# Start-up of a two-layer transformer kernel: input loads reordered under separate semaphores, first norm and weight splits interleaved with the first modulation columns

A Trainium2 kernel in raw Bass, reviewed for correctness before it was run.

## The reference

~~~python
import jax, jax.numpy as jnp
from jax import lax
import numpy as np
D_MODEL = 1024
BATCH = 1
SEQ = 256
DEPTH = 2
HEAD_DIM = 64
BLOCK = 128
SWA_Q_HEADS = 8
SWA_KV_HEADS = 2
SWA_GROUP = SWA_Q_HEADS // SWA_KV_HEADS
SWA_WINDOW = 128
SB_HEADS = 8
ROPE_THETA = 10000.0
SWA_WIDTH = SWA_Q_HEADS * HEAD_DIM
SWA_KV_WIDTH = SWA_KV_HEADS * HEAD_DIM
SB_WIDTH = SB_HEADS * HEAD_DIM
N_BRANCHES = 2
OFF_K_SWA = SWA_WIDTH
OFF_V_SWA = OFF_K_SWA + SWA_KV_WIDTH
OFF_Q_SB = OFF_V_SWA + SWA_KV_WIDTH
OFF_K_SB = OFF_Q_SB + SB_WIDTH
OFF_V_SB = OFF_K_SB + SB_WIDTH
OFF_GATE_SWA = OFF_V_SB + SB_WIDTH
OFF_GATE_SB = OFF_GATE_SWA + D_MODEL
IN_COLS = OFF_GATE_SB + D_MODEL
IN_SPLITS = (OFF_K_SWA, OFF_V_SWA, OFF_Q_SB, OFF_K_SB, OFF_V_SB, OFF_GATE_SWA, OFF_GATE_SB)
PEER_HEADS = 8
PEER_NKEYS = 128
PEER_EXPERTS = PEER_NKEYS * PEER_NKEYS
PEER_TOPK = 16
PEER_QDIM = 256
PEER_HALF = PEER_QDIM // 2
PEER_CHUNK = 128
N_MOD = 6
NORM_EPS = 1e-6
NEG_INF = -1e30
kernel_name = "hybrid_swa_stickbreak_peer_adaln"
def rms_norm(x, g):
    x32 = x.astype(jnp.float32)
    y = x32 * lax.rsqrt(jnp.mean(x32 * x32, axis=-1, keepdims=True) + NORM_EPS)
    return (y * g.astype(jnp.float32)).astype(x.dtype)
def apply_rope(x, positions):
    dh = x.shape[-1]
    half = dh // 2
    inv_freq = jnp.power(ROPE_THETA, -jnp.arange(half, dtype=jnp.float32) * (2.0 / dh))
    ang = positions.astype(jnp.float32)[..., None] * inv_freq
    cos = jnp.cos(ang)[:, :, None, :]
    sin = jnp.sin(ang)[:, :, None, :]
    x32 = x.astype(jnp.float32)
    x1, x2 = x32[..., :half], x32[..., half:]
    return jnp.concatenate([x1 * cos - x2 * sin, x2 * cos + x1 * sin], axis=-1).astype(x.dtype)
def sliding_window_attention(q, k, v, sinks):
    B, S = q.shape[0], q.shape[1]
    nb = S // BLOCK
    qb = q.reshape(B, nb, BLOCK, SWA_KV_HEADS, SWA_GROUP, HEAD_DIM)
    def banded(t):
        tb = t.reshape(B, nb, BLOCK, SWA_KV_HEADS, HEAD_DIM)
        prev = jnp.pad(tb, ((0, 0), (1, 0), (0, 0), (0, 0), (0, 0)))[:, :-1]
        return jnp.concatenate([prev, tb], axis=2)
    kw, vw = banded(k), banded(v)
    scores = jnp.einsum('bnqhgd,bnkhd->bnhgqk', qb, kw).astype(jnp.float32) * (HEAD_DIM ** -0.5)
    qi = jnp.arange(BLOCK)[:, None] + BLOCK
    kj = jnp.arange(2 * BLOCK)[None, :]
    diff = qi - kj
    in_window = (diff >= 0) & (diff < SWA_WINDOW)
    key_abs = jnp.arange(nb)[:, None] * BLOCK - BLOCK + kj
    valid = in_window[None] & (key_abs >= 0)[:, None, :]
    scores = jnp.where(valid[None, :, None, None], scores, NEG_INF)
    sink = jnp.broadcast_to(
        sinks.astype(jnp.float32).reshape(1, 1, SWA_KV_HEADS, SWA_GROUP, 1, 1),
        scores.shape[:-1] + (1,))
    probs = jax.nn.softmax(jnp.concatenate([scores, sink], axis=-1), axis=-1)[..., :-1]
    out = jnp.einsum('bnhgqk,bnkhd->bnqhgd', probs.astype(v.dtype), vw)
    return out.reshape(B, S, SWA_WIDTH)
def stick_breaking_attention(q, k, v):
    B, S = q.shape[0], q.shape[1]
    nb = S // BLOCK
    qb = q.reshape(B, nb, BLOCK, SB_HEADS, HEAD_DIM).transpose(1, 0, 3, 2, 4)
    kt = k.transpose(0, 2, 1, 3)
    vt = v.transpose(0, 2, 1, 3)
    kpos = jnp.arange(S)
    def one_block(args):
        q_blk, blk = args
        z = jnp.einsum('bhqd,bhkd->bhqk', q_blk, kt).astype(jnp.float32) * (HEAD_DIM ** -0.5)
        qpos = blk * BLOCK + jnp.arange(BLOCK)
        strict = kpos[None, :] < qpos[:, None]
        log_1m = jnp.where(strict, jax.nn.log_sigmoid(-z), 0.0)
        between = lax.cumsum(log_1m, axis=3, reverse=True) - log_1m
        attn = jnp.where(strict, jnp.exp(jax.nn.log_sigmoid(z) + between), 0.0)
        return jnp.einsum('bhqk,bhkd->bhqd', attn.astype(vt.dtype), vt)
    out = lax.map(one_block, (qb, jnp.arange(nb)))
    return out.transpose(1, 0, 3, 2, 4).reshape(B, S, SB_WIDTH)
def peer_ffn(h, w_q, sub_keys, u, v):
    B, S, D = h.shape
    q = (h @ w_q).reshape(B, S, PEER_HEADS, 2, PEER_HALF)
    sk = jnp.einsum('bshpd,hpnd->bshpn', q, sub_keys).astype(jnp.float32)
    top_s, top_i = lax.top_k(sk, PEER_TOPK)
    n_cand = PEER_TOPK * PEER_TOPK
    cand_s = (top_s[..., 0, :, None] + top_s[..., 1, None, :]).reshape(B, S, PEER_HEADS, n_cand)
    cand_i = (top_i[..., 0, :, None] * PEER_NKEYS + top_i[..., 1, None, :]).reshape(B, S, PEER_HEADS, n_cand)
    best_s, best_pos = lax.top_k(cand_s, PEER_TOPK)
    expert_idx = jnp.take_along_axis(cand_i, best_pos, axis=-1)
    gates = jax.nn.softmax(best_s, axis=-1)
    n_sel = PEER_HEADS * PEER_TOPK
    nc = (B * S) // PEER_CHUNK
    h_c = h.reshape(nc, PEER_CHUNK, D)
    idx_c = expert_idx.reshape(nc, PEER_CHUNK, n_sel)
    g_c = gates.astype(h.dtype).reshape(nc, PEER_CHUNK, n_sel)
    def chunk(args):
        hc, ic, gc = args
        act = jax.nn.gelu(jnp.einsum('tkd,td->tk', jnp.take(u, ic, axis=0), hc), approximate=False)
        return jnp.einsum('tk,tkd->td', gc * act, jnp.take(v, ic, axis=0))
    return lax.map(chunk, (h_c, idx_c, g_c)).reshape(B, S, D)
def setup_inputs(seed: int = 0) -> dict:
    key = jax.random.key(seed)
    ks = jax.random.split(key, 20)
    f32 = jnp.float32
    d = D_MODEL
    x = jax.random.normal(ks[0], (BATCH, SEQ, d), f32)
    c = jax.random.normal(ks[1], (BATCH, d), f32)
    offsets = jax.random.randint(ks[2], (BATCH, 1), 0, 512, dtype=jnp.int32)
    positions = (offsets + jnp.arange(SEQ, dtype=jnp.int32)[None, :]).astype(jnp.int32)
    ada_w = jax.random.normal(ks[3], (DEPTH, d, N_MOD * d), f32) * d ** -0.5
    ada_b = jax.random.normal(ks[4], (DEPTH, N_MOD * d), f32) * 0.02
    norm1_g = 1.0 + 0.02 * jax.random.normal(ks[5], (DEPTH, d), f32)
    w_in = jax.random.normal(ks[6], (DEPTH, d, IN_COLS), f32) * d ** -0.5
    swa_sinks = jax.random.normal(ks[7], (DEPTH, SWA_Q_HEADS), f32) * 0.5
    w_branch_swa = jax.random.normal(ks[8], (DEPTH, SWA_WIDTH, d), f32) * SWA_WIDTH ** -0.5
    w_branch_sb = jax.random.normal(ks[9], (DEPTH, SB_WIDTH, d), f32) * SB_WIDTH ** -0.5
    w_out = jax.random.normal(ks[10], (DEPTH, d, d), f32) * d ** -0.5
    norm2_g = 1.0 + 0.02 * jax.random.normal(ks[11], (DEPTH, d), f32)
    peer_wq = jax.random.normal(ks[12], (DEPTH, d, PEER_HEADS * PEER_QDIM), f32) * d ** -0.5
    peer_subkeys = jax.random.normal(ks[13], (DEPTH, PEER_HEADS, 2, PEER_NKEYS, PEER_HALF), f32) * PEER_HALF ** -0.5
    peer_u = jax.random.normal(ks[14], (DEPTH, PEER_EXPERTS, d), f32) * d ** -0.5
    peer_v = jax.random.normal(ks[15], (DEPTH, PEER_EXPERTS, d), f32) * PEER_HEADS ** -0.5
    final_g = 1.0 + 0.02 * jax.random.normal(ks[16], (d,), f32)
    return {"x": x, "c": c, "positions": positions, "ada_w": ada_w, "ada_b": ada_b,
            "norm1_g": norm1_g, "w_in": w_in, "swa_sinks": swa_sinks,
            "w_branch_swa": w_branch_swa, "w_branch_sb": w_branch_sb, "w_out": w_out,
            "norm2_g": norm2_g, "peer_wq": peer_wq, "peer_subkeys": peer_subkeys,
            "peer_u": peer_u, "peer_v": peer_v, "final_g": final_g}
def reference(x, c, positions, ada_w, ada_b, norm1_g, w_in, swa_sinks, w_branch_swa, w_branch_sb,
              w_out, norm2_g, peer_wq, peer_subkeys, peer_u, peer_v, final_g):
    B, S = x.shape[0], x.shape[1]
    c_act = jax.nn.silu(c)
    for l in range(DEPTH):
        mod = c_act @ ada_w[l] + ada_b[l]
        shift1, scale1, gate1, shift2, scale2, gate2 = [m[:, None, :] for m in jnp.split(mod, N_MOD, axis=-1)]
        h = rms_norm(x, norm1_g[l]) * (1.0 + scale1) + shift1
        proj = h @ w_in[l]
        q_a, k_a, v_a, q_b, k_b, v_b, g_a, g_b = jnp.split(proj, IN_SPLITS, axis=-1)
        q_a = apply_rope(q_a.reshape(B, S, SWA_Q_HEADS, HEAD_DIM), positions)
        k_a = apply_rope(k_a.reshape(B, S, SWA_KV_HEADS, HEAD_DIM), positions)
        y_a = sliding_window_attention(q_a, k_a, v_a.reshape(B, S, SWA_KV_HEADS, HEAD_DIM), swa_sinks[l])
        y_b = stick_breaking_attention(q_b.reshape(B, S, SB_HEADS, HEAD_DIM),
                                       k_b.reshape(B, S, SB_HEADS, HEAD_DIM),
                                       v_b.reshape(B, S, SB_HEADS, HEAD_DIM))
        merged = (jax.nn.sigmoid(g_a) * (y_a @ w_branch_swa[l])
                  + jax.nn.sigmoid(g_b) * (y_b @ w_branch_sb[l]))
        x = x + gate1 * (merged @ w_out[l])
        h2 = rms_norm(x, norm2_g[l]) * (1.0 + scale2) + shift2
        x = x + gate2 * peer_ffn(h2, peer_wq[l], peer_subkeys[l], peer_u[l], peer_v[l])
    return rms_norm(x, final_g)
_drawn_inputs = setup_inputs
def setup_inputs(seed=0):
    import zlib
    import numpy as np
    out = dict(_drawn_inputs(seed))
    spreads = {}
    factors = {'swa_sinks': 5.8, 'final_g': 2.815}
    for name, (base, spread) in spreads.items():
        noise = np.random.default_rng([zlib.crc32(name.encode()), seed]).standard_normal(out[name].shape)
        drawn = base * np.exp(spread * noise) if base else spread * noise
        out[name] = __import__('jax').numpy.asarray(drawn.astype(out[name].dtype))
    for name, factor in factors.items():
        out[name] = (out[name] * factor).astype(out[name].dtype)
    return out
~~~

## The kernel before

This version passed the check below.

Parts that the change does not touch are left out, as marked.

~~~python
from contextlib import ExitStack
import numpy as np
import concourse.bass as bass
from concourse import mybir
F32 = mybir.dt.float32
F32R = mybir.dt.float32r
BF16 = mybir.dt.bfloat16
I32 = mybir.dt.int32
U32 = mybir.dt.uint32
ACT = mybir.ActivationFunctionType
ALU = mybir.AluOpType
AX = mybir.AxisListType
P = 128
D = 1024
KD = D // P
T = 256
TT = T // P
HD = 64
CH = KD * P
RAW = 4
W = 4
AHEAD = 3
POOL_LOW = 2
N_QA, N_V, N_PAD, N_QB, N_G, N_BR, N_OUT, N_WQ = 5, 5, 2, 8, 16, 8, 8, 16
SPLITS = N_QA + N_V + N_PAD + N_QB + N_G + N_BR + N_OUT + N_WQ
N_ADA, N_ADA1 = 48, 16
N_ADA2 = N_ADA - N_ADA1
ADA_HEADS = N_QA + N_PAD
ADA_STEPS = tuple(range(24))
ADA_BR = (1, 3, 5)
ADA_OUT = ADA_HEADS + len(ADA_STEPS) + len(ADA_BR)
ADA_WQ = (0, 0, 4, 5, 10, 11)
TOPK_WQ = ((1, 0, 0), (2, 0, 1), (3, 0, 2), (3, 0, 3), (6, 1, 0), (7, 1, 1), (8, 1, 2), (9, 1, 3),
           (12, 2, 0), (12, 2, 1), (13, 2, 2), (13, 2, 3))
LOOK = 3
EXP_WQ = 6
SA = 4
AP = 2
AB = SA // AP
M_QA = 0
M_V = M_QA + N_QA
M_PAD = M_V + N_V
M_QB = M_PAD + N_PAD
M_G = M_QB + N_QB
M_BR = M_G + N_G
M_OUT = M_BR + N_BR
M_WQ = M_OUT + N_OUT
assert ADA_OUT + N_OUT + len(ADA_WQ) == N_ADA
assert N_QA == N_V and SPLITS % RAW == 0 and M_G % W == 0
E_QA = 0
E_V = E_QA + N_QA
E_QB = E_V + N_V
E_WQ = E_QB + N_QB + N_G
E_SK = E_WQ + N_WQ
EVACS = E_SK
assert EVACS % 2 == 0
HALF = 64
LAST_HEAD = [5, 6, 7, 8, 10, 12, 14, 16]
UNITS = 16
PICKS = 16
SLOTS = UNITS * PICKS
RING = 14
LATE = 6
RING_BIG = RING - LATE
DIAGS = 8
GROUP = 4
ROW = 2 * D
EXPERTS = 128 * 128
SHORT = [(n, n + 2) for n in range(SLOTS - PICKS, SLOTS - 2, 2)] + [(SLOTS - 2, SLOTS - 1), (SLOTS - 1, SLOTS)]
GROUP_OF = [(n, n + GROUP) for n in range(0, SLOTS - PICKS, GROUP)] + SHORT
GROUPS = len(GROUP_OF)
EARLY = SLOTS // TT + 16
C_ID, C_TRI, C_ROT = 0, 128, 256
C_SWB = 384
C_SBM = C_SWB + 384
C_ONE = C_SBM + P
C_IOTA = C_SBM + T
C_MISC = C_IOTA + 128
NCONST = C_MISC + 4
B_QK = 0
B_VT = B_QK + 13 * T
B_GT = B_VT + TT * 640
B_Y = B_GT + 16 * T
B_MG = B_Y + KD * T
B_AT = B_MG + KD * T
RU = 8
B_SQ = B_GT
B_ADA0 = B_SQ + 8 * T
B_H = B_Y
HB = HALF * T
B_QP = RING_BIG * ROW
QP = 4
B_SKV = B_QP + QP * T
B_Q = B_SKV + 16 * 256
B_SUB = 2 * HB - 16 * P
B_RMS = B_SUB - T
B_ADA = B_RMS - SA * CH
K_CUT, K_VAL, K_CAND, K_CCUT, K_REC, K_BEST8, K_POS = 0, 128, 160, 416, 672, 736, 752
K_BEST = 768
K_RECS = K_BEST + 256
K_PRES = K_RECS + 64
K_EXP = K_PRES + 32
K_SUM = K_EXP + 256
Q_DIAG = B_Q
Q_IDX = Q_DIAG + DIAGS * P
Q_DOT = Q_IDX + SLOTS
Q_ACT = Q_DOT + SLOTS
Q_NEG = Q_ACT + SLOTS
B_TK = Q_NEG + UNITS
B_CACT = max(B_AT + RU * 4 * 384, B_TK + K_SUM + 32)
# ... lines 111 to 113 left out
B_SQT = B_QP
NEG = -1e30
LOWEST = -3.0e38
# ... lines 117 to 119 left out
PI_DOWN = 3.1415925
ROUND = 12582912.0
def constants():
    c = np.zeros((P, NCONST), np.float32)
    a = np.arange(P)
    c[:, C_ID:C_ID + P] = np.eye(P)
    c[:, C_TRI:C_TRI + P] = a[:, None] >= a[None, :]
    for d in range(P):
        lo = d % HD < HD // 2
        c[d + HD // 2 if lo else d - HD // 2, C_ROT + d] = -1.0 if lo else 1.0
    q, k = a[:, None], a[None, :]
    c[:, C_SWB:C_SWB + P] = np.where(k <= q, 0.0, NEG)
    diff = q + P - np.arange(T)[None, :]
    c[:, C_SWB + P:C_SWB + P + T] = np.where((diff >= 0) & (diff < 128), 0.0, NEG)
    c[:, C_SBM:C_SBM + T] = a[:, None] < np.arange(T)[None, :]
    c[:, C_IOTA:C_IOTA + P] = a[None, :]
    half = HD // 2
    inv = np.power(np.float32(10000.0), -np.arange(half, dtype=np.float32) * np.float32(2.0 / HD))
# ... lines 138 to 141 left out
def build(nc, depth, consts, stream, ada, ada_pairs, subkeys, params, xT, cB, pos, final_g, pairs, outT):
    with ExitStack() as ctx:
        def sb(name, shape, dt=F32):
            return ctx.enter_context(nc.sbuf_tensor(name, shape, dt))
        def sem(name):
            return ctx.enter_context(nc.semaphore(name))
        big = sb("big", [P, 2 * HB])
        raw = sb("raw", [P, RAW, CH])
        with nc.sbuf_tensor("wsp", [P, W, 2, CH], F32R) as wsp, nc.sbuf_tensor("hs", [P, 2, KD * T], F32R) as hs:
            pass
        late = sb("late", [P, LATE, ROW])
        x = sb("x", [P, KD * T])
        con = sb("con", [P, NCONST])
        cosT = sb("cosT", [P, T])
        sinT = sb("sinT", [P, T])
        par = sb("par", [P, 72])
        mod = sb("mod", [P, 48])
        modn = sb("modn", [P, N_ADA1])
        gs = sb("gs", [P, 2 * KD])
        fg = sb("fg", [P, KD])
        st = sb("st", [P, 4, 16])
        acc = ctx.enter_context(nc.psum_tensor("acc", [P, 2, 512], F32))
        pg = ctx.enter_context(nc.psum_tensor("pg", [P, 2, 512], F32))
        yac = ctx.enter_context(nc.psum_tensor("yac", [P, 4, 512], F32))
        inputs_in = sem("inputs_in")
        landed = [sem(f"landed{s}") for s in range(RAW)]
        params_in = sem("params_in")
        subkeys_in = sem("subkeys_in")
        first_ada_in = [sem(f"first_ada_in{n}") for n in range(4)]
        ada_in = [sem(f"ada_in{g}") for g in range(AB)]
        vT_done = sem("vT_done")
        vtok_ready = sem("vtok_ready")
        ada_free = sem("ada_free")
        hi_done = sem("hi_done")
        split_done = sem("split_done")
        chunk_done = sem("chunk_done")
        acc_free = sem("acc_free")
        pg_free = sem("pg_free")
        cact_ready = sem("cact_ready")
        angle_done = sem("angle_done")
        rope_table = sem("rope_table")
        mod_ready = sem("mod_ready")
        sq_done = sem("sq_done")
# ... lines 185 to 239 left out
        def adab(g, n=CH):
            return col(B_ADA + g * CH, n)
        def ada_first(a):
            return col(B_MG + a * CH if a < 14 else B_ADA0 + (a - 14) * CH, CH)
        def qk(c):
# ... lines 245 to 258 left out
        class Steps:
            def __init__(self, eng, s):
                self.eng, self.s, self.n = eng, s, 0
            def mark(self, ins):
                self.n += 1
                ins.then_inc(self.s, 1)
            def join(self):
                self.eng.wait_ge(self.s, self.n)
            def link(self, ins):
                self.mark(ins)
                self.join()
            def clear(self):
                if self.n:
                    self.join()
                    self.eng.sem_clear(self.s)
                    self.n = 0
# ... lines 275 to 283 left out
        def raw_landed(eng, L, n, i=0):
            eng.wait_ge(landed[n % RAW], nth(L, SPLITS // RAW * 16, (n // RAW + 1) * 16, i, 16))
        def act_high(act, L, m, i=0):
            raw_landed(act, L, m, i)
            act.wait_ge(chunk_done, nth(L, SPLITS, m + 1, i, 4))
            n = P if M_PAD <= m < M_QB and isinstance(i, int) else CH
            nc.scalar.activation(split(m, 0, 0, n), raw[:, m % RAW, 0:n],
                                 ACT.Copy).then_inc(hi_done, 1)
        def dve_low(dve, L, m, i=0):
            dve.wait_ge(hi_done, nth(L, SPLITS, m + 1, i, 4))
            n = P if M_PAD <= m < M_QB and isinstance(i, int) else CH
            nc.vector.tensor_tensor(split(m, 1, 0, n), raw[:, m % RAW, 0:n],
                                    split(m, 0, 0, n).bitcast(F32),
                                    ALU.subtract).then_inc(split_done, 1)
# ... lines 298 to 301 left out
        TERMS = ((0, 1), (1, 0), (0, 0))
        def product(pe, out, m, k0=0, k1=KD, L=None, source=None):
            mm = None
            for k in range(k0, k1):
                if source is not None:
                    pe.wait_ge(src_done, nth(L, 4 * KD, source * KD + k + 1))
                for n, (a, b) in enumerate(TERMS):
                    mm = pe.matmul(out, split(m, a, k * P, (k + 1) * P), hs[:, b, k * T:(k + 1) * T],
                                   start=(k == k0 and n == 0), stop=(k == k1 - 1 and n == 2))
            return mm
        block = ctx.enter_context(nc.Block())
        @block.sync
        def _(sp):
            sp.dma_start(con[:, :], consts).then_inc(inputs_in, 16)
            sp.dma_start(x[:, :], xT).then_inc(inputs_in, 16)
            sp.dma_start(cact, cB).then_inc(inputs_in, 16)
            sp.dma_start(cosT[:, :].bitcast(I32), pos).then_inc(inputs_in, 16)
            sp.dma_start(fg[:, :], final_g).then_inc(inputs_in, 16)
            def load(n, L, i, per):
                src = stream[nth(L, SPLITS, n, i, per), :, :]
                sp.dma_start(raw[:, n % RAW, :], src).then_inc(landed[n % RAW], 16)
            def load_next(L, n, i=0, per=4):
                sp.wait_ge(split_done, nth(L, SPLITS, n - RAW + 1, i, per))
                load(n, L, i, per)
            for a in range(N_ADA1):
                sp.dma_start(ada_first(a), ada[a, :, :]).then_inc(first_ada_in[a // 4], 16)
                if a % 4 == 3:
                    sp.dma_start(raw[:, a // 4, :], stream[a // 4, :, :]).then_inc(landed[a // 4], 16)
            for L in range(depth):
                if L:
                    sp.wait_ge(topk_done, L * UNITS)
                sp.dma_start(par[:, :], params[L, :, :]).then_inc(
                    params_in, 16)
                sp.dma_start(col(B_SUB, 2 * CH), subkeys[L, :, :]).then_inc(
                    subkeys_in, 16)
                for i in range(SPLITS // 4):
                    for c in range(4):
                        load_next(L, RAW + c, i)
            sp.wait_ge(xn_done, (2 * depth + 1) * KD)
            sp.dma_start(outT, col(B_H, KD * T)).then_inc(out_stored, 16)
            sp.wait_ge(out_stored, 16)
        @block.tensor
        def _(pe):
            pe.sem_inc(chunk_done, W)
            def ssq(norm):
                for k in range(KD):
                    pe.wait_ge(sq_done, norm // 2 * KD + k + 1)
                    mm = pe.matmul(yac[:, 1, 0:T], ones, col(B_SQ + k * T, T),
                                   start=(k == 0), stop=(k == KD - 1))
# ... lines 351 to 361 left out
            def turn(L, t, source):
# ... lines 363 to 370 left out
                if t == 0:
                    mm.then_inc(y0T_done, 1)
            def by_features(L, m, e, i=0, source=None):
                pe.wait_ge(acc_free, nth(L, EVACS, e + 1, i, 4))
                chunk_split(pe, L, m, i)
# ... lines 376 to 474 left out
                    for p in range(2):
                        mm = pe.matmul(out[:, (2 * t + p) * P:(2 * t + p + 1) * P],
                                       col(B_QP + (2 * h + p) % QP * T + t * P, P),
                                       col(B_SUB + (2 * h + p) * P, P), start=True, stop=True)
                mm.then_inc(sk_done, 1)
            def add_pick(L, n):
                t = n // (SLOTS // TT)
                pe.wait_ge(diag_done, nth(L, SLOTS, n + 1))
                for w in range(2):
                    mm = pe.matmul(yac[:, 2 * t + w, :], diag(n), row(n)[:, D + w * 512:D + (w + 1) * 512],
                                   start=(n % (SLOTS // TT) == 0), stop=(n % (SLOTS // TT) == SLOTS // TT - 1))
                mm.then_inc(slot_done, 1)
            pe.wait_ge(inputs_in, 80)
            for L in range(depth):
                if L == 0:
                    ssq(1)
                first_two(L, M_QA, E_QA, 0)
                for c in range(2, N_QA):
                    by_features(L, M_QA + c, E_QA + c)
                for c in range(N_V):
                    by_features(L, M_V + c, E_V + c)
                    rotate(L, c)
                for m in range(M_PAD, M_QB):
                    chunk_split(pe, L, m)
                    pe.matmul(yac[:, 2, 0:2], split(m, 0, 0, P), split(m, 1, 0, 2),
# ... lines 500 to 510 left out
                for i in range(N_BR // 4):
                    for c in range(4):
                        chunk_split(pe, L, M_BR + c, i)
                        pe.wait_ge(pg_free, nth(L, N_BR + N_OUT, c + 1, i, 4))
                        first = None if c else 1
                        product(pe, pg[:, c % 2, 0:T], M_BR + c, 0, 4, L, first)
                        product(pe, pg[:, c % 2, T:2 * T], M_BR + c, 4, 8, L, first).then_inc(chunk_done, 1)
                for i in range(N_OUT // 4):
                    for c in range(4):
                        chunk_split(pe, L, M_OUT + c, i)
                        pe.wait_ge(pg_free, nth(L, N_BR + N_OUT, N_BR + c + 1, i, 4))
                        product(pe, pg[:, c % 2, 0:T], M_OUT + c, L=L,
                                source=None if c else 2).then_inc(chunk_done, 1)
                ssq(nth(L, 2, 2))
                first_two(L, M_WQ, E_WQ, 3)
# ... lines 526 to 544 left out
        def _(act):
# ... lines 546 to 548 left out
            def squares(k0, k1):
                for k in range(k0, k1):
                    nc_act.activation(col(B_SQ + k * T, T), x[:, k * T:(k + 1) * T], ACT.Square).then_inc(sq_done, 1)
            def root(norm):
                if norm % 2 == 0 or norm == 1:
                    act.preload_act_table(ACT.Sqrt)
                act.wait_ge(ssq_done, norm)
                nc_act.activation(rms, yac[:, 1, 0:T], ACT.Sqrt, bias=eps, scale=1.0 / D).then_inc(rms_done, 1)
            def modulated(L, w):
# ... lines 558 to 597 left out
                act.preload_act_table(ACT.Gelu)
            def pick_gelu(L, g):
                act.wait_ge(dot_done, nth(L, GROUPS, g + 1))
                n, end = GROUP_OF[g]
                nc_act.activation(col(Q_ACT + n, end - n), col(Q_DOT + n, end - n),
                                  ACT.Gelu).then_inc(gelu_done, 1)
            def pick_diag(L, g):
                act.wait_ge(weight_done, nth(L, GROUPS, g + 1))
                for n in range(*GROUP_OF[g]):
                    if n >= DIAGS:
                        act.wait_ge(slot_done, nth(L, SLOTS, n - DIAGS + 1))
                    nc_act.activation(diag(n), ident, ACT.Copy, scale=col(Q_ACT + n)).then_inc(diag_done, 1)
            act.wait_ge(inputs_in, 80)
            nc_act.activation(cact, cact, ACT.Silu).then_inc(cact_ready, 1)
            act.wait_ge(angle_done, 1)
            nc_act.activation(sinT[:, :], qk(0), ACT.Sin)
            nc_act.activation(cosT[:, :], qk(1), ACT.Sin).then_inc(rope_table, 1)
            for L in range(depth):
                if L == 0:
                    for m in range(AHEAD):
                        act_high(act, L, m)
                    squares(0, KD)
                root(nth(L, 2, 1))
                act.wait_ge(mod_ready, nth(L, 1, 1))
                modulated(L, 0)
                a.clear()
                for c in range(N_QA):
                    act_high(act, L, M_QA + c + AHEAD)
                    store(L, M_QA + c, E_QA + c, qk(c if c < 4 else 12))
                for c in range(N_V):
                    act_high(act, L, M_V + c + AHEAD)
                    store(L, M_V + c, E_V + c, att(c, 1)[:, 0:T])
                for m in range(M_PAD, M_QB):
                    act_high(act, L, m + AHEAD)
                act.preload_act_table_set("natural_log_exp_and_others")
                for s in range(N_QB + N_G + 1):
                    if s < N_QB + N_G:
                        act_high(act, L, M_QB + s + AHEAD)
                    if 1 <= s:
                        c = s - 1
# ... lines 638 to 643 left out
                for k in range(KD):
# ... lines 645 to 647 left out
                    nc_act.activation(hs[:, 0, k * T:(k + 1) * T], col(B_Y + k * T, T),
                                      ACT.Copy).then_inc(src_hi, 1)
                a.clear()
                act.preload_act_table(ACT.Sigmoid)
                act.wait_ge(acc_free, nth(L, EVACS, E_WQ + 2))
                for i in range(N_BR // 4):
                    for c in range(4):
                        both = col(B_GT, 16 * T).rearrange("p (b c t) -> p b c t", b=2, t=T)[
                            :, :, bass.ds(nth(i, 4, c), 1), :].rearrange("p b c t -> p b (c t)")
                        nc_act.activation(both, both, ACT.Sigmoid).then_inc(sig_done, 1)
                        act_high(act, L, M_BR + c + AHEAD, i)
                chunk_used(act, L, M_BR + N_BR - 1)
                for k in range(KD):
# ... lines 661 to 663 left out
                for c in range(N_OUT):
                    act_high(act, L, M_OUT + c + AHEAD)
                    if c:
                        out_square(L, c - 1)
                out_square(L, N_OUT - 1)
                root(nth(L, 2, 2))
                modulated(L, 1)
                a.clear()
                for c in range(N_WQ):
                    if M_WQ + c + AHEAD < SPLITS:
                        act_high(act, L, M_WQ + c + AHEAD)
                    store(L, M_WQ + c, E_WQ + c, col(B_QP + c % QP * T, T))
                    if c == 1:
# ... lines 677 to 682 left out
                for g in range(GROUPS):
# ... lines 684 to 692 left out
                    if L + 1 < depth and GROUP_OF[g][1] == SLOTS - 6:
                        act.wait_ge(slot_done, nth(L, SLOTS, SLOTS - 8))
                        act_high(act, L + 1, 0)
                        act_high(act, L + 1, 1)
                    if L + 1 < depth and GROUP_OF[g][1] == SLOTS - 4:
                        act.wait_ge(slot_done, nth(L, SLOTS, SLOTS - 7))
                        act_high(act, L + 1, 2)
                    if g % 4 == 0 and g // 4 + 1 < UNITS:
                        pick_exp(L, g // 4 + 1)
                act.preload_act_table(ACT.Sqrt)
                act.wait_ge(slot_done, nth(L, SLOTS, SLOTS))
                nc_act.activation(col(B_YT1, D // 2), yac[:, 2, :], ACT.Copy).then_inc(ytok_taken, 1)
                for w in range(2):
                    act.wait_ge(x1_taken, 2 * L + w + 1)
                    nc_act.activation(col(B_SQT + w * 4 * P, 4 * P).rearrange("p (k t) -> p k t", t=P),
                                      token_half(x[:, :], 1, 4 * w, 4 * w + 4), ACT.Square).then_inc(sq1_done, 1)
                a.clear()
            root(2 * depth + 1)
        @block.vector
        def _(dve):
            v = nc.vector
            d = Steps(dve, dve_step)
            dve.sem_inc(pg_free, 2)
            def normalised(norm, gain, low=None):
                dve.wait_ge(rms_done, norm)
                d.link(v.reciprocal(rms, rms))
                for k in range(KD):
                    v.scalar_tensor_tensor(col(B_H + k * T, T), x[:, k * T:(k + 1) * T], gain[:, k:k + 1], rms,
                                           ALU.mult, ALU.mult).then_inc(xn_done, 1)
                if low:
                    for k in range(KD):
                        low(k)
            def source(L, s, w):
                def low(k):
                    dve.wait_ge(src_hi, nth(L, 4 * KD, s * KD + k + 1))
                    v.scalar_tensor_tensor(hs[:, 1, k * T:(k + 1) * T], col(B_H + k * T, T),
                                           mod[:, 24 * w + k:24 * w + k + 1],
                                           hs[:, 0, k * T:(k + 1) * T].bitcast(F32),
                                           ALU.add, ALU.subtract).then_inc(src_done, 1)
                normalised(nth(L, 2, w + 1), gs[:, w * KD:(w + 1) * KD], low)
            def source_low(L, s, src):
                for k in range(KD):
                    dve.wait_ge(src_hi, nth(L, 4 * KD, s * KD + k + 1))
                    v.tensor_tensor(hs[:, 1, k * T:(k + 1) * T], col(src + k * T, T),
                                    hs[:, 0, k * T:(k + 1) * T].bitcast(F32),
                                    ALU.subtract).then_inc(src_done, 1)
            def ada_column(w, out):
                return v.tensor_tensor_reduce(w, w, cact, 1.0, 0.0, ALU.mult, ALU.add, out)
            def ada_next(L, a):
                dve.wait_ge(ada_in[a // AP % AB], nth(L, N_ADA // SA * 16, (a // SA + 1) * 16))
                out = mod[:, N_ADA1 + a:N_ADA1 + a + 1] if a < N_ADA2 else modn[:, a - N_ADA2:a - N_ADA2 + 1]
                ada_column(adab(a % SA), out).then_inc(ada_free, 1)
            def rope(L, n):
                c = n if n < 4 else 12
                dve.wait_ge(rot_done, nth(L, 5, n + 1))
                r = pg[:, n % 2, 0:T]
                d.mark(v.tensor_tensor(att(n, 0)[:, 0:T], r, sinT[:, :], ALU.mult))
                d.link(v.tensor_tensor(qk(c), qk(c), cosT[:, :], ALU.mult))
                v.tensor_tensor(qk(c), qk(c), att(n, 0)[:, 0:T], ALU.add).then_inc(rope_done, 1)
            def head_d1(L, u):
                dve.wait_ge(sc_done, nth(L, UNITS, u + 1))
                z, s = pg[:, u % 2, 0:384], st[:, u % 4, :]
                if u < 8:
                    d.link(v.scalar_tensor_tensor(att(u, 0), z, HD ** -0.5, con[:, C_SWB:C_SWB + 384],
                                                  ALU.mult, ALU.add))
                    d.mark(v.tensor_reduce(s[:, 0:1], att(u, 0)[:, 0:P], AX.X, ALU.max))
                    d.link(v.tensor_reduce(s[:, 1:2], att(u, 0)[:, P:384], AX.X, ALU.max))
                    v.tensor_scalar(s[:, 2:4], s[:, 0:2], sinks[:, u:u + 1], -1.0, ALU.max,
                                    ALU.mult).then_inc(d1_done, 1)
                else:
                    v.scalar_tensor_tensor(att(u, 0)[:, 0:T], z[:, 0:T], HD ** -0.5,
                                           con[:, C_SBM:C_SBM + T], ALU.mult, ALU.mult)
                    v.scalar_tensor_tensor(att(u, 0)[:, T:384], z[:, T:384], HD ** -0.5,
                                           con[:, C_SBM:C_SBM + P], ALU.mult, ALU.mult).then_inc(d1_done, 1)
            def masked(dst, src):
                v.tensor_tensor(dst[:, 0:T], src[:, 0:T], con[:, C_SBM:C_SBM + T], ALU.mult)
# ... lines 769 to 813 left out
            def topk_record(L, i):
# ... lines 815 to 819 left out
                d.mark(v.tensor_copy(rec, top(K_REC, 64).bitcast(U32)))
                v.tensor_scalar(col(Q_NEG + i), top(K_BEST8, 1), -1.0, None, ALU.mult).then_inc(topk_done, 1)
                d.join()
                eqs = [top(K_CAND, 256).rearrange("p (r a) -> p r a", a=16),
                       top(K_CCUT, 256).rearrange("p (r a) -> p r a", a=16)]
                for p in range(2):
                    d.mark(v.tensor_tensor(eqs[p], rec[:, 32 + 16 * p:48 + 16 * p].unsqueeze(2).to_broadcast(shape),
                                           iota16.unsqueeze(1).to_broadcast(shape), ALU.is_equal))
                d.join()
                for p in range(2):
                    d.mark(v.tensor_tensor(eqs[p], eqs[p], rec[:, 16 * p:16 * p + 16].unsqueeze(1).to_broadcast(shape),
                                           ALU.mult))
                d.join()
                for p in range(2):
                    d.mark(v.tensor_reduce(top(K_PRES + 16 * p, 16), eqs[p], AX.X, ALU.add))
                d.join()
                d.link(v.tensor_scalar(top(K_PRES, 16), top(K_PRES, 16), 128.0, float(L * EXPERTS), ALU.mult, ALU.add))
                d.link(v.tensor_tensor(top(K_PRES, 16), top(K_PRES, 16), top(K_PRES + 16, 16), ALU.add))
# ... lines 838 to 845 left out
            def next_mods(L):
                dve.wait_ge(params_in, nth(L, 16, 16))
                d.link(v.tensor_tensor(mod[:, 0:N_ADA1], modn[:, :], par[:, 0:N_ADA1], ALU.add))
                v.scalar_tensor_tensor(gs[:, 0:KD], mod[:, 8:16], 1.0, par[:, 48:56],
                                       ALU.add, ALU.mult).then_inc(mod_ready, 1)
            def add_half(t, k):
# ... lines 852 to 862 left out
                                                 col(Q_DOT + n))
                ins.then_inc(dot_done, 1)
            def unit_gates(L, u):
                dve.wait_ge(gexp_done, nth(L, UNITS, u + 1))
                d.link(v.reciprocal(top(K_SUM + 16 + u, 1), top(K_SUM + u, 1)))
                d.link(v.tensor_scalar(top(K_EXP + 16 * u, 16), top(K_EXP + 16 * u, 16), top(K_SUM + 16 + u, 1), None,
                                       ALU.mult))
            def pick_weights(L, g):
                dve.wait_ge(gelu_done, nth(L, GROUPS, g + 1))
                n, end = GROUP_OF[g]
                a = col(Q_ACT + n, end - n)
                v.tensor_tensor(a, a, top(K_EXP + n, end - n), ALU.mult).then_inc(weight_done, 1)
            dve.wait_ge(inputs_in, 80)
            ang, cang, turns = qk(0), qk(1), qk(2)
            d.link(v.tensor_copy(cang, cosT[:, :].bitcast(I32)))
            d.link(v.tensor_scalar(ang, cang, invf, None, ALU.mult))
            d.link(v.tensor_scalar(turns, ang, 1.0 / (2 * np.pi), None, ALU.mult))
            d.link(v.tensor_scalar(turns, turns, ROUND, None, ALU.add))
            d.link(v.tensor_scalar(turns, turns, ROUND, None, ALU.subtract))
            for part in (TWO_PI_1, TWO_PI_2, TWO_PI_3):
                d.link(v.scalar_tensor_tensor(ang, turns, -part, ang, ALU.mult, ALU.add))
            d.link(v.tensor_scalar(cang, ang, np.pi / 2, None, ALU.add))
            d.link(v.tensor_scalar(turns, cang, np.pi, -2 * np.pi, ALU.is_gt, ALU.mult))
            d.link(v.tensor_tensor(cang, cang, turns, ALU.add))
            v.tensor_scalar(cang, cang, PI_DOWN, -PI_DOWN, ALU.min, ALU.max)
            v.tensor_scalar(ang, ang, PI_DOWN, -PI_DOWN, ALU.min, ALU.max).then_inc(angle_done, 1)
            dve.wait_ge(rope_table, 1)
            d.clear()
            dve.wait_ge(cact_ready, 1)
            for a in range(N_ADA1):
                dve.wait_ge(first_ada_in[a // 4], 64)
                d.mark(ada_column(ada_first(a), modn[:, a:a + 1]))
            d.clear()
            for L in range(depth):
                if L == 0:
                    for m in range(AHEAD):
                        dve_low(dve, L, m)
                    next_mods(L)
                source(L, 0, 0)
                d.clear()
                for m in range(M_QB):
                    dve_low(dve, L, m + AHEAD)
                    if m < N_QA:
                        ada_next(L, m)
                    elif m < M_PAD:
                        rope(L, m - M_V)
                    else:
                        ada_next(L, N_QA + m - M_PAD)
                for c in (0, 2, 4):
                    n = min(2, N_V - c)
                    dve.wait_ge(vT_done, nth(L, N_V, c + n))
                    dst = col(B_VT, TT * 640).rearrange("p (t f) -> p t f", t=TT)
# ... lines 915 to 918 left out
                for s in range(N_QB + N_G):
                    dve_low(dve, L, M_QB + s + AHEAD)
                    if s in ADA_STEPS:
                        ada_next(L, ADA_HEADS + ADA_STEPS.index(s))
# ... lines 923 to 934 left out
                dve.wait_ge(ada_free, nth(L, N_ADA, 24))
                d.link(v.tensor_tensor(mod[:, N_ADA1:40], mod[:, N_ADA1:40], par[:, N_ADA1:40], ALU.add))
                d.link(v.scalar_tensor_tensor(gs[:, KD:2 * KD], mod[:, 32:40], 1.0, par[:, 56:64],
                                              ALU.add, ALU.mult))
                d.clear()
                for i in range(N_BR // 4):
                    for c in range(4):
                        dve_low(dve, L, M_BR + c + AHEAD, i)
                        if 4 * i + c in ADA_BR:
                            ada_next(L, ADA_HEADS + len(ADA_STEPS) + ADA_BR.index(4 * i + c))
# ... lines 945 to 947 left out
                        gb = big[:, bass.ds(nth(i, 4 * T, B_GT + (8 + c) * T), T)]
                        d.mark(v.tensor_tensor(ga, ga, pg[:, c % 2, 0:T], ALU.mult))
                        d.link(v.tensor_tensor(gb, gb, pg[:, c % 2, T:2 * T], ALU.mult))
                        v.tensor_tensor(big[:, bass.ds(nth(i, 4 * T, B_MG + c * T), T)], ga, gb,
# ... lines 952 to 962 left out
                for c in range(N_WQ):
                    if M_WQ + c + AHEAD < SPLITS:
                        dve_low(dve, L, M_WQ + c + AHEAD)
                    for n, step in enumerate(ADA_WQ):
                        if step == c:
# ... lines 968 to 973 left out
                dve.wait_ge(ada_free, nth(L, N_ADA, N_ADA))
                d.link(v.tensor_tensor(mod[:, 40:48], mod[:, 40:48], par[:, 40:48], ALU.add))
                d.clear()
                for u in range(UNITS):
                    unit_gates(L, u)
                    for q, g in enumerate(g for g in range(GROUPS) if GROUP_OF[g][0] // PICKS == u):
# ... lines 980 to 990 left out
                        if L + 1 < depth:
                            if GROUP_OF[g] == SHORT[0]:
                                next_mods(L + 1)
                            if GROUP_OF[g][1] == SLOTS - 4:
                                dve_low(dve, L + 1, 0)
                                dve_low(dve, L + 1, 1)
                            if GROUP_OF[g][1] == SLOTS - 2:
                                dve_low(dve, L + 1, 2)
                    d.clear()
                dve.wait_ge(slot_done, nth(L, SLOTS, SLOTS))
                v.tensor_copy(col(B_YT1 + D // 2, D // 2), yac[:, 3, :]).then_inc(ytok_taken, 1)
                for w in range(2):
                    dve.wait_ge(yT_done, nth(L, 2, w + 1))
                    for k in range(4 * w, 4 * w + 4):
                        ins = add_half(1, k)
                    ins.then_inc(x1_taken, 1)
                d.clear()
            normalised(2 * depth + 1, fg)
        @block.gpsimd
        def _(pool):
            g = nc.gpsimd
            for L in range(depth):
                def load_ada(a):
                    n = L * N_ADA + a
                    if n >= SA:
                        pool.wait_ge(ada_free, n - SA + AP)
                    pool.dma_start(adab(a % SA, AP * CH), ada_pairs[n // AP, :, :]).then_inc(
                        ada_in[a // AP % AB], 16)
                for a in range(0, N_ADA, AP):
                    load_ada(a)
                def gather(n):
                    if RING_BIG <= n < RING_BIG + W:
                        pool.wait_ge(chunk_done, (L + 1) * SPLITS + n - RING_BIG + 1)
                    if n == RING_BIG + W:
                        pool.wait_ge(h2tok_done, L * TT + TT)
                    if n >= RING:
                        pool.wait_ge(slot_done, L * SLOTS + n - RING + 1)
                    g.indirect_dma_start(row(n), None, pairs,
                                         bass.IndirectOffsetOnAxis(ap=col(Q_IDX + n).bitcast(U32), axis=0)).then_inc(
                        row_in[n % RING], 16)
                for n in range(SLOTS):
                    if n % PICKS == 0:
                        pool.wait_ge(index_done, L * UNITS + n // PICKS + 1)
                    gather(n)
def to_stream(w):
# ... lines 1036 to 1038 left out
def kernel(x, c, positions, ada_w, ada_b, norm1_g, w_in, swa_sinks, w_branch_swa, w_branch_sb,
           w_out, norm2_g, peer_wq, peer_subkeys, peer_u, peer_v, final_g):
    import concourse.bacc as bacc
    from concourse.bass_utils import run_bass_kernel_spmd as run
# ... lines 1043 to 1047 left out
    heads = np.arange(8).reshape(2, 4).T.ravel()
    swa_cols = (heads[:, None] * HD + np.arange(HD)[None, :]).ravel()
    off = np.cumsum([0, 512, 128, 128, 512, 512, 512, 1024, 1024])
    qa, ka, va, qb, kb, vb, ga, gb = [np.arange(off[n], off[n + 1]) for n in range(8)]
# ... lines 1052 to 1054 left out
    def columns(v, n):
        return arr(v).reshape(depth, n, P).transpose(0, 2, 1)
    params = np.zeros((depth, P, 72), f32)
    params[:, :, 0:48] = columns(ada_b, 48)
    params[:, :, 48:56] = columns(norm1_g, KD)
    params[:, :, 56:64] = columns(norm2_g, KD)
    params[:, :, 64:72] = arr(swa_sinks)[:, None, :]
    sub = arr(peer_subkeys).reshape(depth, 2, 8, P, P).transpose(0, 1, 4, 2, 3)
    sub = np.ascontiguousarray(sub.reshape(depth, 2, P, CH).transpose(0, 2, 1, 3)).reshape(depth, P, 2 * CH)
    ada = np.zeros((depth * N_ADA + N_ADA1, P, CH), f32)
    ada[:depth * N_ADA] = ada_w.reshape(depth, D, N_ADA, P).transpose(0, 2, 3, 1).reshape(-1, P, CH)
    whole = np.zeros((depth * SPLITS + RAW, P, CH), f32)
    stream = whole[:depth * SPLITS].reshape(depth, SPLITS, P, CH)
# ... lines 1068 to 1088 left out
    aps = [nc.dram_tensor(k, v.shape, mybir.dt.from_np(v.dtype), kind="ExternalInput").ap()
           for k, v in arrays.items()]
    out = nc.dram_tensor("outT", (P, KD * T), F32, kind="ExternalOutput").ap()
# ... lines 1092 to 1095 left out
~~~

## The change

The change shortens the time before the first projection. The single `inputs_in` semaphore becomes `con_in`, `c_in`, `x_in` and `gain_in`, so PE, ACT and DVE no longer wait for all five inputs at once, and the sixteen first modulation blocks arrive in pairs on eight semaphores, with `x`, `par` and the first weight chunks among them. On the Vector engine the reciprocal of the first norm and the first two low splits move into the modulation loop, so that `normalised` can start as soon as the modulation is known. The Scalar engine does the squares and the root before it splits weights, and the Pool queue holds its prefetch until the first blocks are in.

~~~diff
--- before.py
+++ after.py
@@ -162,13 +162,16 @@
         st = sb("st", [P, 4, 16])
         acc = ctx.enter_context(nc.psum_tensor("acc", [P, 2, 512], F32))
         pg = ctx.enter_context(nc.psum_tensor("pg", [P, 2, 512], F32))
         yac = ctx.enter_context(nc.psum_tensor("yac", [P, 4, 512], F32))
-        inputs_in = sem("inputs_in")
+        con_in = sem("con_in")
+        c_in = sem("c_in")
+        x_in = sem("x_in")
+        gain_in = sem("gain_in")
         landed = [sem(f"landed{s}") for s in range(RAW)]
         params_in = sem("params_in")
         subkeys_in = sem("subkeys_in")
-        first_ada_in = [sem(f"first_ada_in{n}") for n in range(4)]
+        first_ada_in = [sem(f"first_ada_in{n}") for n in range(KD)]
         ada_in = [sem(f"ada_in{g}") for g in range(AB)]
         vT_done = sem("vT_done")
         vtok_ready = sem("vtok_ready")
         ada_free = sem("ada_free")
@@ -311,28 +314,40 @@
             return mm
         block = ctx.enter_context(nc.Block())
         @block.sync
         def _(sp):
-            sp.dma_start(con[:, :], consts).then_inc(inputs_in, 16)
-            sp.dma_start(x[:, :], xT).then_inc(inputs_in, 16)
-            sp.dma_start(cact, cB).then_inc(inputs_in, 16)
-            sp.dma_start(cosT[:, :].bitcast(I32), pos).then_inc(inputs_in, 16)
-            sp.dma_start(fg[:, :], final_g).then_inc(inputs_in, 16)
+            sp.dma_start(cosT[:, :].bitcast(I32), pos).then_inc(con_in, 16)
+            sp.dma_start(con[:, :], consts).then_inc(con_in, 16)
+            sp.dma_start(cact, cB).then_inc(c_in, 16)
             def load(n, L, i, per):
                 src = stream[nth(L, SPLITS, n, i, per), :, :]
                 sp.dma_start(raw[:, n % RAW, :], src).then_inc(landed[n % RAW], 16)
             def load_next(L, n, i=0, per=4):
                 sp.wait_ge(split_done, nth(L, SPLITS, n - RAW + 1, i, per))
                 load(n, L, i, per)
-            for a in range(N_ADA1):
-                sp.dma_start(ada_first(a), ada[a, :, :]).then_inc(first_ada_in[a // 4], 16)
-                if a % 4 == 3:
-                    sp.dma_start(raw[:, a // 4, :], stream[a // 4, :, :]).then_inc(landed[a // 4], 16)
+            def load_first(k):
+                for a in (k, KD + k):
+                    sp.dma_start(ada_first(a), ada[a, :, :]).then_inc(first_ada_in[k], 16)
+            load_first(0)
+            load_first(1)
+            sp.dma_start(x[:, :], xT).then_inc(x_in, 16)
+            sp.dma_start(par[:, :], params[0, :, :]).then_inc(params_in, 16)
+            load_first(2)
+            load_first(3)
+            load(0, 0, 0, 0)
+            load_first(4)
+            load_first(5)
+            load(1, 0, 0, 0)
+            load_first(6)
+            load_first(7)
+            load(2, 0, 0, 0)
+            load(3, 0, 0, 0)
+            sp.dma_start(fg[:, :], final_g).then_inc(gain_in, 16)
             for L in range(depth):
                 if L:
                     sp.wait_ge(topk_done, L * UNITS)
-                sp.dma_start(par[:, :], params[L, :, :]).then_inc(
-                    params_in, 16)
+                    sp.dma_start(par[:, :], params[L, :, :]).then_inc(
+                        params_in, 16)
                 sp.dma_start(col(B_SUB, 2 * CH), subkeys[L, :, :]).then_inc(
                     subkeys_in, 16)
                 for i in range(SPLITS // 4):
                     for c in range(4):
@@ -483,9 +498,9 @@
                 for w in range(2):
                     mm = pe.matmul(yac[:, 2 * t + w, :], diag(n), row(n)[:, D + w * 512:D + (w + 1) * 512],
                                    start=(n % (SLOTS // TT) == 0), stop=(n % (SLOTS // TT) == SLOTS // TT - 1))
                 mm.then_inc(slot_done, 1)
-            pe.wait_ge(inputs_in, 80)
+            pe.wait_ge(con_in, 32)
             for L in range(depth):
                 if L == 0:
                     ssq(1)
                 first_two(L, M_QA, E_QA, 0)
@@ -606,21 +621,25 @@
                 for n in range(*GROUP_OF[g]):
                     if n >= DIAGS:
                         act.wait_ge(slot_done, nth(L, SLOTS, n - DIAGS + 1))
                     nc_act.activation(diag(n), ident, ACT.Copy, scale=col(Q_ACT + n)).then_inc(diag_done, 1)
-            act.wait_ge(inputs_in, 80)
+            act.wait_ge(c_in, 16)
             nc_act.activation(cact, cact, ACT.Silu).then_inc(cact_ready, 1)
             act.wait_ge(angle_done, 1)
             nc_act.activation(sinT[:, :], qk(0), ACT.Sin)
             nc_act.activation(cosT[:, :], qk(1), ACT.Sin).then_inc(rope_table, 1)
             for L in range(depth):
                 if L == 0:
-                    for m in range(AHEAD):
-                        act_high(act, L, m)
+                    act.wait_ge(x_in, 16)
                     squares(0, KD)
                 root(nth(L, 2, 1))
+                if L == 0:
+                    act_high(act, L, 0)
+                    act_high(act, L, 1)
                 act.wait_ge(mod_ready, nth(L, 1, 1))
                 modulated(L, 0)
+                if L == 0:
+                    act_high(act, L, 2)
                 a.clear()
                 for c in range(N_QA):
                     act_high(act, L, M_QA + c + AHEAD)
                     store(L, M_QA + c, E_QA + c, qk(c if c < 4 else 12))
@@ -712,11 +731,14 @@
         def _(dve):
             v = nc.vector
             d = Steps(dve, dve_step)
             dve.sem_inc(pg_free, 2)
-            def normalised(norm, gain, low=None):
+            def inverse(norm):
                 dve.wait_ge(rms_done, norm)
                 d.link(v.reciprocal(rms, rms))
+            def normalised(norm, gain, low=None):
+                if norm > 1:
+                    inverse(norm)
                 for k in range(KD):
                     v.scalar_tensor_tensor(col(B_H + k * T, T), x[:, k * T:(k + 1) * T], gain[:, k:k + 1], rms,
                                            ALU.mult, ALU.mult).then_inc(xn_done, 1)
                 if low:
@@ -871,9 +893,9 @@
                 dve.wait_ge(gelu_done, nth(L, GROUPS, g + 1))
                 n, end = GROUP_OF[g]
                 a = col(Q_ACT + n, end - n)
                 v.tensor_tensor(a, a, top(K_EXP + n, end - n), ALU.mult).then_inc(weight_done, 1)
-            dve.wait_ge(inputs_in, 80)
+            dve.wait_ge(con_in, 32)
             ang, cang, turns = qk(0), qk(1), qk(2)
             d.link(v.tensor_copy(cang, cosT[:, :].bitcast(I32)))
             d.link(v.tensor_scalar(ang, cang, invf, None, ALU.mult))
             d.link(v.tensor_scalar(turns, ang, 1.0 / (2 * np.pi), None, ALU.mult))
@@ -885,21 +907,27 @@
             d.link(v.tensor_scalar(turns, cang, np.pi, -2 * np.pi, ALU.is_gt, ALU.mult))
             d.link(v.tensor_tensor(cang, cang, turns, ALU.add))
             v.tensor_scalar(cang, cang, PI_DOWN, -PI_DOWN, ALU.min, ALU.max)
             v.tensor_scalar(ang, ang, PI_DOWN, -PI_DOWN, ALU.min, ALU.max).then_inc(angle_done, 1)
-            dve.wait_ge(rope_table, 1)
             d.clear()
             dve.wait_ge(cact_ready, 1)
-            for a in range(N_ADA1):
-                dve.wait_ge(first_ada_in[a // 4], 64)
-                d.mark(ada_column(ada_first(a), modn[:, a:a + 1]))
-            d.clear()
+            for k in range(KD):
+                dve.wait_ge(first_ada_in[k], 32)
+                for a in (k, KD + k):
+                    d.mark(ada_column(ada_first(a), modn[:, a:a + 1]))
+                if k == 4:
+                    inverse(1)
+                if k == 5:
+                    dve_low(dve, 0, 0)
+                if k == 6:
+                    dve_low(dve, 0, 1)
             for L in range(depth):
                 if L == 0:
-                    for m in range(AHEAD):
-                        dve_low(dve, L, m)
+                    d.join()
                     next_mods(L)
                 source(L, 0, 0)
+                if L == 0:
+                    dve_low(dve, L, 2)
                 d.clear()
                 for m in range(M_QB):
                     dve_low(dve, L, m + AHEAD)
                     if m < N_QA:
@@ -1004,8 +1032,9 @@
                     for k in range(4 * w, 4 * w + 4):
                         ins = add_half(1, k)
                     ins.then_inc(x1_taken, 1)
                 d.clear()
+            dve.wait_ge(gain_in, 16)
             normalised(2 * depth + 1, fg)
         @block.gpsimd
         def _(pool):
             g = nc.gpsimd
@@ -1015,8 +1044,10 @@
                     if n >= SA:
                         pool.wait_ge(ada_free, n - SA + AP)
                     pool.dma_start(adab(a % SA, AP * CH), ada_pairs[n // AP, :, :]).then_inc(
                         ada_in[a // AP % AB], 16)
+                if L == 0:
+                    pool.wait_ge(first_ada_in[KD - 1], 32)
                 for a in range(0, N_ADA, AP):
                     load_ada(a)
                 def gather(n):
                     if RING_BIG <= n < RING_BIG + W:
~~~

## The check

The check is the build for the chip, then a run in the instruction-level simulator with its race detector on. The run must end, and the outputs must be finite and agree with the reference within bounds. The ways it can end:

A. it passes
B. a data race: two accesses to the same memory (SBUF, PSUM or DRAM) that nothing orders, a PSUM bank conflict among them
C. a semaphore race: a wait that different increments can meet, or an increment or clear that is not ordered with a wait and can change what the wait sees
D. deadlock or hang: instructions wait on each other for ever, whether the build finds the cycle, the simulator stops, or the run times out
E. NaN or inf turns up in an output or on the way
F. wrong values: finite, but they differ from the reference by more than the check allows
G. a read of memory that was never written or still holds another tile's data, or an access out of bounds
H. the build refuses the kernel: no space, an operand or instruction that the hardware rules do not allow, or a check of the builder such as low-precision accumulation
I. the chip stops the program with an error

## The review, before the run

**Input semaphores.** `con_in` counts two DMAs, and both PE and DVE wait for 32. `c_in`, `x_in` and `gain_in` each count one DMA and are waited at 16. Each `first_ada_in[k]` gets two DMAs and is waited at 32. No wait can be met by a partial set.

ACT no longer waits for the constants directly. Its `Sin` follows `angle_done`, and its root follows `ssq_done`; DVE and PE raise these after their own `con_in` waits. DVE reads `x` only after `rms_done`, which follows ACT's `x_in` wait. `fg` is read after `dve.wait_ge(gain_in, 16)`. Safe.

**Parameters and weight chunks.** `par` for layer 0 is loaded once up front, and layer 1 still waits on `topk_done`, so `params_in` reaches 16 and then 32 as `next_mods` expects. `load(0..3, 0, 0, 0)` gives each `landed` slot its first 16. Safe.

**Dropped `rope_table` wait.** `rope` reads `sinT` and `cosT` on DVE. `rms_done` comes from a later ACT instruction than both `Sin` activations, and `inverse(1)` waits for it. The old code already relied on a later instruction's increment covering an earlier one: `angle_done` covers the unmarked write of `cang`. ACT's later stores to `qk` follow `mod_ready`, so they are ordered too.

**Deadlock.** ACT needs `angle_done`, `x_in` and `ssq_done` before root, then splits chunks 0 and 1. DVE waits `rms_done` at k=4, `hi_done` 1 at k=5 and 2 at k=6, then raises `mod_ready`. ACT runs `modulated` and then chunk 2; DVE runs `source` and then low split 2. The orders agree and there is no cycle. Pool waits only for a DMA.

**Overlays.** `ada_first` covers columns 10752..25088 and 6656..8704. Squares use 4608..6656, `B_H` 8704..10752, `cact` 25088..26112, the modulation ring 26368..30464, `rms` 30464..30720. They are disjoint. Stores into the `att` area come after `mod_ready`.

**`dve_step`.** After the first clear there are 16 marks plus the reciprocal, so `d.join()` waits for 17. That orders the `modn` writes before `next_mods` reads them. `rms` is joined inside `inverse`.

**Least trusted place: `gs` between `next_mods(0)` and `normalised(1, ...)`.** `next_mods` ends with `v.scalar_tensor_tensor(gs[:, 0:KD], ...).then_inc(mod_ready, 1)`. That is not a `d.link`, and DVE never waits on `mod_ready`. The next DVE instruction comes from `source(0, 0, 0)`, which calls `normalised(1, gs[:, 0:KD], low)`.

In the old version `normalised` began with `dve.wait_ge(rms_done, norm)` and `d.link(v.reciprocal(rms, rms))`. The join on the reciprocal also covered the earlier `gs` write. Now `if norm > 1: inverse(norm)` skips this for norm 1, and the reciprocal ran back at k=4, before `gs` was written. The `d.join()` before `next_mods` and the link inside it on `mod` also precede the `gs` write.

So the first `v.scalar_tensor_tensor(..., gain[:, k:k + 1], rms, ...)` reads `gs[:, 0:1]` as a per-partition scalar straight after the instruction that writes it, with no semaphore between. The Trainium skill's page "VectorE: DVE Perf Modes" says the drain does not make such a same-engine read-after-write safe, and reports exactly a `[P,1]` operand read stale.

The rest of the kernel treats DVE as needing such waits: `d.link` on nearly every dependent step, and DVE waiting on its own `ada_free`. Layer 1 and the second norms still pass through `inverse`, so only layer 0's first norm is exposed. A simulator that executes in program order may still give right numbers, but the race detector should report the pair.

**Numerics.** The arithmetic is unchanged.

Chances: A 8%, B 86%, C 1%, D 1%, E 0.5%, F 2%, G 1%, H 0.5%, I 0%.

Forecast: B

## The result

The version failed with a data race.

~~~text
RaceCondition: Single-core race (core 0)
READ(gs) without proper synchronization with prior op WRITE(gs) which is DVE instruction #50, but this READ is only synchronized with DVE instructions through #49.
Prior Instruction I-8893 : DVE TensorScalarPtr wait:S[dve_step]>=18 out=[dt.float32@gs_set:[[16, 128], [1, 8]]] in=[dt.float32@mod_set+8:[[48, 128], [1, 8]], 1, dt.float32@par_set+48:[[72, 128], [1, 8]]] op0=AluOpType.add reverse0=False op1=AluOpType.mult reverse1=False apply_transpose=False is_tensor_scalar_addr=False is_scalar_tensor_tensor=True is_tensor_tensor_scan=False negate_second_output=False  update:S[mod_ready]++1
Current Instruction I-8894 : DVE TensorScalarPtr out=[dt.float32@big_set+8704:[[32768, 128], [1, 256]]] in=[dt.float32@x_set:[[2048, 128], [1, 256]], dt.float32@gs_set:[[16, 128], [1, 1]], dt.float32@big_set+30464:[[32768, 128], [1, 256]]] op0=AluOpType.mult reverse0=False op1=AluOpType.mult reverse1=False apply_transpose=False is_tensor_scalar_addr=False is_scalar_tensor_tensor=True is_tensor_tensor_scan=False negate_second_output=False  update:S[xn_done]++1
~~~

## The repair

A later version passed the same check. Against the failing version:

~~~diff
--- before.py
+++ after.py
@@ -732,18 +732,20 @@
             v = nc.vector
             d = Steps(dve, dve_step)
             dve.sem_inc(pg_free, 2)
             def inverse(norm):
                 dve.wait_ge(rms_done, norm)
                 d.link(v.reciprocal(rms, rms))
             def normalised(norm, gain, low=None):
                 if norm > 1:
                     inverse(norm)
+                else:
+                    dve.wait_ge(mod_ready, 1)
                 for k in range(KD):
                     v.scalar_tensor_tensor(col(B_H + k * T, T), x[:, k * T:(k + 1) * T], gain[:, k:k + 1], rms,
                                            ALU.mult, ALU.mult).then_inc(xn_done, 1)
                 if low:
                     for k in range(KD):
                         low(k)
             def source(L, s, w):
                 def low(k):
                     dve.wait_ge(src_hi, nth(L, 4 * KD, s * KD + k + 1))
~~~

## Why

The fault is an ordering that the old code got as a by-product and the change removed. In the failing version `normalised` begins with `if norm > 1: inverse(norm)`. For norm 1, the reciprocal is instead issued earlier, in the modulation loop, by `if k == 4: inverse(1)`.

On DVE at layer 0 the events then run in this order.

1. The loop marks 16 modulation columns on `dve_step`, and the reciprocal inside `inverse(1)` is also marked on it. `d.join()` therefore waits for 17.
2. `next_mods(0)` adds `modn` and `par` into `mod[:, 0:N_ADA1]` under `d.link`. That mark is number 18, and the link waits for it.
3. `next_mods` then writes `gs[:, 0:KD]` and raises only `mod_ready`. The message shows this instruction as I-8893, with `wait:S[dve_step]>=18` and `update:S[mod_ready]++1`, which matches the count.
4. `source(L, 0, 0)` calls `normalised`, which skips `inverse` and issues its first multiply at once. I-8894 is the k = 0 trip. It writes `big_set+8704`, which is `B_H` (3328 + 1280 + 4096 = 8704), and it reads `x_set` at offset 0, one column of `gs_set` at offset 0, and `rms` at 30464.

I-8894 carries no wait. DVE's last wait on its own work was for mark 18, the `mod` write just before the `gs` write. That is the message's "synchronized with DVE instructions through #49", with the `gs` write being #50.

In the old version `normalised` always ran `dve.wait_ge(rms_done, norm)` and `d.link(v.reciprocal(rms, rms))` before its multiplies. The reciprocal was issued after the `gs` write, and waiting for its mark also covered that write, by the checker's account. Moving the reciprocal ahead of `next_mods` moved this cover to the wrong side of the `gs` write. The `d.join()` added before `next_mods` also comes too early to help.

The repair adds `else: dve.wait_ge(mod_ready, 1)` to the norm 1 path. `mod_ready` is incremented by the `gs` write itself on completion, so this wait names the right producer. It is a cure rather than a silencing: the read cannot start before the write is done. It cannot deadlock, because the increment comes from an instruction already issued ahead of the wait on the same engine. Other waiters, such as ACT's `act.wait_ge(mod_ready, nth(L, 1, 1))`, are not disturbed, since `wait_ge` consumes nothing.

Nothing else was changed, and the repaired version passes. The split input semaphores, the dropped `rope_table` wait, the moved weight splits and the Pool wait therefore have no part in the failure. Layer 1's first norm and the later norms still go through `inverse`, which waits on a mark issued after their gain is written.

Putting a `d.link` on the `gs` write would probably serve only if `mod_ready` were still raised for ACT as well (not run). The evidence does not settle whether the simulator's numbers were right despite the race, because the run stopped on the report.

## On a chip

It may do harm on a chip: the Trainium skill's page "VectorE: DVE Perf Modes" reports a `[P,1]` operand read stale when the next DVE instruction uses it with no semaphore between. Here that would feed whatever `gs` held before this write into at least the first feature block of layer 0's first norm. The measured producer there was `tensor_reduce`, not `scalar_tensor_tensor`, and this kernel was not run on a chip.

## The review in hindsight

The review named both the letter and the exact pair of accesses. The deciding step was asking what the removed reciprocal had been ordering besides `rms`: "The join on the reciprocal also covered the earlier `gs` write." It then checked each remaining candidate: `mod_ready` is not waited on by DVE, and both the `d.join()` and the link on `mod` come before the `gs` write.

Its count of 17 marks before `next_mods` agrees with the message's `dve_step` value of 18 after the `mod` link. Its claim that only layer 0's first norm was exposed agrees with a repair that touches only that path. The places it closed as safe, among them the dropped `rope_table` wait and the overlays, raised nothing in the repaired version's passing run. No real flaw shows.

## What to carry to other kernels

When an instruction with a completion wait is moved earlier, list every write that lies between its new place and its old place, because the wait may have covered those too. On VectorE, program order does not order a write against the next instruction's read of it, least of all for a `[P,1]` scalar operand. Check that a wait between the write and the reader is on a semaphore raised by the producer, by a later compute instruction of the same engine, or by another engine's instruction that follows that engine's own wait for one of these, at a count that needs this increment, and that a producer signalling another engine is also covered by its own engine's wait (direct or through such a chain) or explicit drain where that engine reads the result.
